# A change to a kernel

A Trainium2 kernel in raw Bass. Each change is traced through the code before it is run; then its result is given, and at the end why.

## The inputs

From the reference program:

~~~python
D_MODEL = 1024
BATCH = 1
SEQ = 256
DEPTH = 2
HEAD_DIM = 64
N_RET_HEADS = 6
N_ATTN_HEADS = 6
N_GMLP_GROUPS = 4
GMLP_GROUP_DIM = 64
RET_WIDTH = N_RET_HEADS * HEAD_DIM
ATTN_WIDTH = N_ATTN_HEADS * HEAD_DIM
GMLP_WIDTH = N_GMLP_GROUPS * GMLP_GROUP_DIM
MIX_WIDTH = RET_WIDTH + ATTN_WIDTH + GMLP_WIDTH
IN_PROJ_WIDTH = 4 * RET_WIDTH + 3 * ATTN_WIDTH + 2 * GMLP_WIDTH
RET_CHUNK = 128
GMLP_CHUNK = 128
DILATED_PATTERNS = ((128, 1), (512, 4), (2048, 16))
ROPE_THETA = 10000.0
FFN_HIDDEN = ((8 * D_MODEL + 3 * 256 - 1) // (3 * 256)) * 256
EPS = 1e-6
DEPTH_2 = 1
GRID_W = 64
CTX_LEN = 256
SSD_EXPAND = 2
D_INNER = SSD_EXPAND * D_MODEL
SSD_HEADDIM = 64
SSD_HEADS = D_INNER // SSD_HEADDIM
SSD_GROUPS = 4
SSD_STATE = 128
SSD_CONV = 5
SSD_CHUNK = 128
D_BC = SSD_GROUPS * SSD_STATE
D_XBC = D_INNER + 2 * D_BC
POOL_WINDOWS = (2, 4, 8, 16)
POOL_WIDTH = D_MODEL
POOL_GROUPS = len(POOL_WINDOWS)
POOL_GROUP_DIM = POOL_WIDTH // POOL_GROUPS
MOE_GROUPS = 4
def setup_inputs(seed=0):
    out = dict(first_inputs(seed))
    for name, value in second_inputs(seed + 1).items():
        if name != "x":
            out[name + "_2"] = value
    return out
def setup_inputs(seed=0):
    import zlib
    import numpy as np
    out = dict(_drawn_inputs(seed))
    spreads = {}
    factors = {'ctx_2': 8.0,
     'c_ctx_2': 8.0,
     'b_gate_2': 6.802,
     'conv_b_2': 57.187,
     'd_skip_2': 64.0,
     'ssd_norm_g_2': 5.235,
     'ln2_b_2': 2.971,
     'b_router_group_2': 20.561,
     'b_router_expert_2': 8.0}
    for name, (base, spread) in spreads.items():
        noise = np.random.default_rng([zlib.crc32(name.encode()), seed]).standard_normal(out[name].shape)
        drawn = base * np.exp(spread * noise) if base else spread * noise
        out[name] = __import__('jax').numpy.asarray(drawn.astype(out[name].dtype))
    for name, factor in factors.items():
        out[name] = (out[name] * factor).astype(out[name].dtype)
    return out
~~~

## The kernel

This version passes the check below. Parts that the changes do not touch are left out, as marked.

~~~python
import numpy as np
from contextlib import ExitStack, contextmanager
import concourse.bass as bass
from concourse import mybir
F32 = mybir.dt.float32
F32R = mybir.dt.float32r
I32 = mybir.dt.int32
ALU = mybir.AluOpType
ACT = mybir.ActivationFunctionType
AXX = mybir.AxisListType.X
P = 128
D = 1024
FF = 2816
NEG = -1e30
SLOT = 4096
# ... lines 16 to 29 left out
    out, at = {}, 0
# ... lines 31 to 34 left out
def constants():
# ... lines 36 to 62 left out
    cst = np.concatenate([np.asarray(c[n], np.float32) for n, _ in CST], axis=1)
    cst1 = np.concatenate([np.asarray(c[n], np.float32) for n, _ in CST1], axis=1)
# ... lines 65 to 77 left out
class Marks:
# ... lines 79 to 89 left out
    def at(self, *key):
        if self.final:
            return self.value[key]
        return None, 0
# ... lines 94 to 96 left out
    def then_inc(self, sem, step):
        if self.made is not None:
            self.made.then_inc(sem, step)
        self.engine.latest = (sem, self.engine.marks.count[id(sem)])
        return self
# ... lines 102 to 104 left out
    def wait_ge(self, sem, n):
        if self.e is not None and sem is not None and self.passed.get(id(sem), 0) < n:
            self.passed[id(sem)] = n
            self.e.wait_ge(sem, n)
# ... lines 109 to 145 left out
    def activation(self, o, i, f, **k):
        return self.do("activation", o, i, f, **k)
# ... lines 148 to 171 left out
def weights(A):
    units, quarters, first = [], [], {}
# ... lines 174 to 177 left out
    def begin(*key):
        first[key] = len(units), len(quarters)
# ... lines 180 to 203 left out
    def columns(key, w, c0, n):
        begin(key)
# ... lines 206 to 213 left out
    begin("merged")
# ... lines 215 to 234 left out
def program(nc, A, out):
    st = ExitStack()
    with st:
# ... lines 238 to 240 left out
        at = marks.at
        sig = lambda s, *keys: marks.up(s, 1, keys)
# ... lines 243 to 295 left out
        s_mm, s_turn = sem("matmul_done"), sem("turn_done")
        s_hi, s_act = sem("split_hi"), sem("act_done")
# ... lines 298 to 308 left out
        s_w = [[sem(f"expert{i}") for i in range(9)]] + [[sem(f"expert{r}_{i}") for i in range(8)] for r in range(1, ROUNDS)]
        s_round = [None] + [{e: sem(f"round{r}_{e}") for e in ("pe", "act", "dve")} for r in range(1, ROUNDS)]
        units, quarters, first, n1 = weights(A)
# ... lines 312 to 316 left out
        for n, (u, _, _, _) in enumerate(quarters):
# ... lines 318 to 322 left out
        def split_of(n):
            _, hi, lo = parts_of(n)
            a = quarters[n][2]
            return fold(hi, a), fold(lo, a)
        def by_vector(n):
# ... lines 328 to 332 left out
            if n_quarters1 <= n < first["merged",][1]:
# ... lines 334 to 397 left out
        ZS = view(25856, 2, 256)
        SQ = view(26368, 1, 256)[:, 0, :]
        GSA, GSB = view(0, 8, 256), fold(ring[:, SLOT:SLOT + 2048], 8)
        dcol, ghalf, bhalf = stat[:, 128:144], stat[:, 144:160], stat[:, 240:256]
# ... lines 402 to 442 left out
        steps = [(c, d) for c in range(16) for d in range(2)]
# ... lines 444 to 446 left out
        B = lambda *key: ps[:, bank_of[key], :]
# ... lines 448 to 474 left out
        def tensor(t):
            turn, frees = list(range(8)), [()] * 8
            def take(key, *free, hold=False):
                b = turn.pop(0)
                for k in frees[b]:
                    t.wait_ge(*at(*k))
                frees[b], bank_of[key] = free, b
                if not hold:
                    turn.append(b)
                return ps[:, b, :]
# ... lines 485 to 510 left out
            def layer(l):
# ... lines 512 to 531 left out
                def z_quarter(u, i):
# ... lines 533 to 546 left out
                    made.then_inc(*sig(s_mm, ("split_done", n), *([("z", l, u, 1)] if i == 3 else [])))
# ... lines 548 to 653 left out
                for x in range(4):
                    out_quarter(x, 0)
                    out_quarter(x, 1).then_inc(*sig(s_mm, ("split_done", n0 + x)))
# ... lines 657 to 673 left out
                for i in range(2):
                    for x in range(4, 8):
                        made = out_quarter(x, i)
                        if i:
                            made.then_inc(*sig(s_mm, ("split_done", n0 + x), *([("pr", l, 1)] if x == 7 else [])))
# ... lines 679 to 719 left out
                for m in range(2, 22):
                    bk = take(("up", l, m), ("ff", l, m))
                    for a in range(2):
# ... lines 723 to 726 left out
                        made.then_inc(*sig(s_mm, ("split_done", n), *([("up", l, m)] if a else [])))
# ... lines 728 to 742 left out
                for k in range(18):
# ... lines 744 to 746 left out
                    down(k, 1).then_inc(*sig(s_mm, ("split_done", n0 + k)))
# ... lines 748 to 751 left out
                for k in range(18, 22):
                    made = down(k, 1)
                    made.then_inc(*sig(s_mm, ("split_done", n0 + k), *([("dn", l, 1)] if k == 21 else [])))
# ... lines 755 to 767 left out
                    made.then_inc(*sig(s_turn, ("in", name, i, q)))
            def inputs_ready(name):
                for i in range(2):
                    for q in range(2):
                        t.wait_ge(*at("inh", name, i, q))
                        t.wait_ge(*at("inl", name, i, q))
            def chunk(o, n, s0, s1):
                wh, wl = split(n)
                for k in range(8):
                    made = mm3(fold(o[:, 0:256 * (s1 - s0)], s1 - s0), wh[:, k, :], wl[:, k, :], HHH[:, s0:s1, k, :], HHL[:, s0:s1, k, :], k == 0, k == 7)
                return made
            def convolution():
                q0 = first["dt",][1]
                inputs_ready("ctx")
                for n in range(4):
                    bk = take(("cv", n - 1), ("conv", n - 1) if n else ("cv", -1, "kept"), hold=True)
                    chunk(bk, q0 + n, 0, 1)
                    if n in (0, 2):
                        turn_in("seq", X, n // 2)
                inputs_ready("seq")
                bk = take(("dcol",), ("dcol",))
                t.wait_ge(*at("dskip_in"))
                t.matmul(bk[:, 0:16], C("half")[0:2, :], small[0:2, R_DSK:R_DSK + 16], True, True).then_inc(*sig(s_mm, ("dsk",)))
                def finished(n):
                    chunk(B("cv", n - 1)[:, 256:512], q0 + n, 1, 2).then_inc(*sig(s_mm, ("cv", n - 1), ("split_done", q0 + n)))
                    drop(("cv", n - 1))
                finished(0)
                for m in range(24):
                    c = 4 * CONV_UNITS[m // 4] + m % 4
                    if m < 3:
                        finished(m + 1)
                    else:
                        bk = take(("cv", m), ("conv", m))
                        chunk(bk if c < 20 else bk[:, 256:512], q0 + 1 + m, 0 if c < 20 else 1, 2).then_inc(*sig(s_mm, ("cv", m), ("split_done", q0 + 1 + m)))
                    if m >= 2:
                        to_tokens(m - 2)
                    if m == 1:
                        bk = take(("dtt",), ("dtraw",))
                        t.wait_ge(*at("cv", -1, "kept"))
# ... lines 807 to 825 stand in the diff
                    return
                bk = take(("tk", m), ("tk", m, "kept"))
                t.wait_ge(*at("silu", m))
                for i in range(2):
                    made = t.transpose(bk[:, tok(i)], TCS[m % 3][:, tok(i)], ident)
                if c < 16:
                    for i in range(2):
                        made = t.transpose(bk[:, tok(2 + i)], XST[:, c, tok(i)], ident)
                made.then_inc(*sig(s_turn, ("tk", m)))
            def dt_sums():
                bk = take(("dts",), ("wc",), ("acs",))
                t.wait_ge(*at("aa"))
                f_, r_ = slice(0, 32), slice(32, 64)
                for tile, d, terms in (
                        (0, f_, [("tgt", 0), ("ones", 1)]), (0, r_, [("tlt", 0)]),
                        (1, f_, [("tgt", 1)]), (1, r_, [("tlt", 1), ("ones", 0)]),
                        (2, f_, [("tle", 2)]), (2, r_, [("tge", 2), ("ones", 3)]),
                        (3, f_, [("tle", 3), ("ones", 2)]), (3, r_, [("tge", 3)])):
                    made = summed(bk[:, tile * 64 + d.start:tile * 64 + d.stop], [(C(n), AA[:, a, d]) for n, a in terms])
                made.then_inc(*sig(s_mm, ("dts",)))
            def state_sum(g):
                for d in range(2):
                    bk = take(("st", g, d), ("h0", g, d))
                    t.wait_ge(*at("xw", g, d))
                    for m in range(4, 8):
                        t.wait_ge(*at("tk", m, "kept"))
                    summed(bk, [(BCT[:, i, tok(g)], XW[:, d, i, :]) for i in range(2)]).then_inc(*sig(s_mm, ("st", g, d)))
            def scan():
                def c_by_b(g):
                    bk = take(("cb", g), ("mb", 8 * g + 7), hold=True)
                    for m in range(4, 12):
                        t.wait_ge(*at("silu", m))
                    for i in range(2):
                        made = t.matmul(bk[:, i * 256:(i + 1) * 256], BT[:, g, tok(i)], CT[:, g, :], True, True)
                    made.then_inc(*sig(s_mm, ("cb", g)))
                def carried(g, d, i):
                    bk = take(("yo", g, d, i), ("yo", g, d, i, "kept"))
                    t.wait_ge(*at("h0", g, d))
                    t.matmul(bk, CT[:, g, tok(i)], H0T[:, d, half(g)], True, True).then_inc(*sig(s_mm, ("yo", g, d, i)))
                def spread(n):
                    c, d = steps[n]
                    for e in range(2):
                        col = d * 32 + 2 * c + e
                        bk = take(("sp", n, e), ("ex", n, e))
                        t.wait_ge(*at("kr"))
                        t.wait_ge(*at("acsr", 0))
# ... lines 872 to 882 stand in the diff
                        take(("y", c), ("ysum", c), hold=True)
                    bk = B("y", c)
                    for e in range(2):
                        t.wait_ge(*at("mb", n))
                    late, early, _ = parts_in[d]
                    for x, (cols, o) in enumerate(((early, slice(0, 256)), (late, slice(128, 256))) if d == 0 else ((late, slice(0, 256)), (early, slice(0, 128)))):
                        for e in range(2):
                            h = 2 * c + e
                            made = t.matmul(bk[64 * e:64 * e + 64, o], XL[:, x if d == 0 else 1 - x, h * 64:h * 64 + 64], ED[n % 3][:, e, cols], d == 0 and x == 0, False)
                    made.then_inc(*sig(s_mm, ("ho", n)))
                    if d == 0:
                        return
                    g = c // 4
                    for i in range(2):
                        t.wait_ge(*at("yo", g, 1, i, "sum"))
                        made = t.matmul(bk[:, tok(i)], YO[g % 2][:, i, tok(c % 4)], ident, False, i == 1)
                    made.then_inc(*sig(s_mm, ("y", c)))
                    drop(("y", c))
                c_by_b(0)
                for d in range(2):
                    for i in range(2):
                        carried(0, d, i)
                spread(0)
                spread(1)
                for n in range(32):
                    g, x = divmod(n, 8)
                    if x == 0 and g:
# ... lines 910 to 916 stand in the diff
                    if g < 3 and x == 6:
                        c_by_b(g + 1)
                drop(("cb", 3))
            def two_chunks(n, key, free, src):
                bk = take(key, *free)
                for a in range(2):
                    wh, wl = split(n + a)
                    for k in range(8):
                        hi, lo = src(k)
                        made = mm3(bk[:, a * 256:(a + 1) * 256], wh[:, k, :], wl[:, k, :], hi, lo, k == 0, k == 7)
                    made.then_inc(*sig(s_mm, ("split_done", n + a), *([key] if a else [])))
            def gates():
                n0 = first["u",][1]
                for u in range(2):
                    bks = [take(("u", u, i), ("u", u, i, "kept"), hold=True) for i in range(2)]
                    for a in range(4):
                        wh, wl = split(n0 + 4 * u + a)
                        for i in range(2):
                            for k in range(2):
                                kk = 2 * a + k
                                made = mm3(bks[i], HHH[:, 1, kk, tok(i)], HHL[:, 1, kk, tok(i)], wh[:, k, :], wl[:, k, :], kk == 0, kk == 7)
                            if a == 3 and i == 0:
                                made.then_inc(*sig(s_mm, ("u", u, 0)))
                        made.then_inc(*sig(s_mm, ("split_done", n0 + 4 * u + a), *([("u", u, 1)] if a == 3 else [])))
                    drop(("u", u, 0), ("u", u, 1))
                bk = take(("ss",), ("ss", "kept"))
                t.wait_ge(*at("sacc", 15))
                t.matmul(bk[:, 0:256], ones, SACC, True, True).then_inc(*sig(s_mm, ("ss",)))
                def pooled():
                    for c2 in range(4):
                        bk = take(("df", c2), ("df", c2, "kept"))
                        t.wait_ge(*at("pm_in"))
                        for u in range(2):
                            for i in range(2):
                                t.wait_ge(*at("u", u, i, "kept"))
                        for a in range(2):
                            c = 2 * c2 + a
                            made = summed(bk[:, a * 256:(a + 1) * 256], [(U[:, i, tok(c)], PM[:, c2 * 2 + i, :]) for i in range(2)])
                        made.then_inc(*sig(s_mm, ("df", c2)))
# ... lines 956 to 968 left out
                for u in range(4):
# ... lines 970 to 974 left out
                    for a in range(2):
                        for h in range(2):
# ... lines 977 to 981 left out
                            made.then_inc(*sig(s_mm, ("split_done", n), *([("ba", u)] if a and h else [])))
# ... lines 983 to 997 left out
                for k in range(8):
# ... lines 999 to 1001 left out
                    if k < 4:
                        out_quarter(k, 1).then_inc(*sig(s_mm, ("split_done", n0 + k)))
# ... lines 1004 to 1110 left out
        def scalar(s):
            made_hi = [0]
            def hi_to(n):
                while made_hi[0] < min(n, len(quarters)):
                    k = made_hi[0]
                    raw, hi, _ = parts_of(k)
                    s.wait_ge(*at("raw", quarters[k][0]))
                    if k >= 4:
                        s.wait_ge(*at("split_done", k - 4))
                    s.activation(hi, raw, ACT.Copy).then_inc(*sig(s_hi, ("hi", k)))
                    made_hi[0] += 1
            def squared_sum(key, x, h, col):
                if h in junk:
                    s.wait_ge(*junk[h])
                s.activation(JUNK[:, h, :], x, ACT.Square, scale=1.0 / 32, accum_out=stat[:, col:col + 1]).then_inc(*sig(s_act, key))
# ... lines 1126 to 1135 left out
            def norm_scaled(j, i):
# ... lines 1137 to 1143 left out
                for k in range(4):
                    made = s.activation(HTR[:, 4 + k, tok(i)], B("xt", j, i, 1)[:, tok(k)], ACT.Identity, scale=gcol(g + 4 + k, 1))
# ... lines 1146 to 1150 left out
            def silu_copies(o, bk, cuts, key):
                for a, b, f in cuts:
                    made = s.activation(o[:, a:b], bk[:, a:b], f)
                made.then_inc(*sig(s_act, key))
            def layer(l):
# ... lines 1156 to 1166 left out
                def exps(h):
                    pp = PP[:, h % 2, :]
                    s.wait_ge(*at("nm", l, h))
                    for i, (c0, n) in enumerate(((0, 128), (128, 256))):
                        made = s.activation(pp[:, c0:c0 + n], pp[:, c0:c0 + n], ACT.Exp, bias=stat[:, 28 + 2 * h + i:29 + 2 * h + i], scale=0.125,
# ... lines 1172 to 1186 left out
                def squared(name, o, x):
                    s.wait_ge(*at("gs", l, name))
# ... lines 1189 to 1282 left out
            def turn_in(name, i, which, z):
                c = tok(i)
                for q in (1, 0):
                    if q:
                        s.wait_ge(*at("in", name, i, q))
                        for k in range(4):
                            f = 4 + k
                            made = s.activation(HH[:, z, f, c], B("in", name, i, q)[:, tok(k)], ACT.Identity, scale=modc_mul(f, 1, which), bias=modc_add(f, 1, which))
# ... lines 1291 to 1293 left out
                        s.wait_ge(*at("in", name, i, q, "made"))
                    if name == "seq":
                        for n in of_unit[n1 - 3]:
                            s.wait_ge(*at("hi", n))
                            s.wait_ge(*at("lo", n))
                    s.activation(HHH[:, z, 4 * q:4 * q + 4, c], HH[:, z, 4 * q:4 * q + 4, c], ACT.Copy).then_inc(*sig(s_act, ("inh", name, i, q)))
            def convolution():
                q0 = n1q
                for i in range(2):
                    turn_in("seq", i, 0, 1)
                def centred(m, c):
                    i, s0 = c % 2, 0 if c < 20 else 1
                    s.wait_ge(*at("cv", m))
                    if m >= 2:
                        s.wait_ge(*at("silu", m - 2))
                    s.activation(CA[:, i, s0:2, :], B("cv", m)[:, s0 * 256:512].rearrange("p (a b) -> p a b", b=256), ACT.Identity,
                                 scale=colT[:, 1, 48 + c:49 + c]).then_inc(*sig(s_act, ("centre", m)))
                def activate(m):
                    c = 4 * CONV_UNITS[m // 4] + m % 4
                    i = c % 2
                    dst = XST[:, c, :] if c < 16 else BT[:, c - 16, :] if c < 20 else CT[:, c - 20, :]
                    s.wait_ge(*at("conv", m))
                    if c < 20:
                        if m >= 3 and 4 * CONV_UNITS[(m - 3) // 4] + (m - 3) % 4 < 20:
                            s.wait_ge(*at("tk", m - 3))
                        s.activation(TCS[m % 3], CA[:, i, 0, :], ACT.Silu, bias=gcol(40 + c, 1))
                    s.activation(dst, CA[:, i, 1, :], ACT.Silu, bias=gcol(40 + c, 1)).then_inc(*sig(s_act, ("silu", m)))
                s.wait_ge(*at("cv", -1))
                s.activation(DTT, B("cv", -1)[0:64, :], ACT.Copy).then_inc(*sig(s_act, ("cv", -1, "kept")))
                for m in range(24):
                    hi_to(q0 + 1 + m + 4)
                    c = 4 * CONV_UNITS[m // 4] + m % 4
                    centred(m, c)
                    if m:
                        activate(m - 1)
                    if m >= 2:
                        to_tokens(m - 2)
                    if m == 1:
                        s.wait_ge(*at("dt0"))
# ... lines 1333 to 1353 stand in the diff
                if c >= 20 or c % 2:
                    return
                s.wait_ge(*at("tk", m))
                dst = XC[:, :, tok(c)] if c < 16 else BCT[:, :, tok(c - 16)]
                made = s.activation(dst, fold(B("tk", m)[:, 0:256], 2), ACT.Copy)
                if c < 16:
                    made = s.activation(XL[:, :, tok(c)], fold(B("tk", m)[:, 256:512], 2), ACT.Copy)
                made.then_inc(*sig(s_act, ("tk", m, "kept")))
            def state_kept(g):
                s.wait_ge(*at("st", g, 0))
                s.wait_ge(*at("xw", g, 0))
                s.wait_ge(*at("xw", g, 1))
                s.activation(H0T[:, 0, half(g)], B("st", g, 0), ACT.Copy).then_inc(*sig(s_act, ("h0", g, 0)))
            def scan():
                q0 = first["merged",][1]
                s.wait_ge(*at("st", 3, 0))
                s.wait_ge(*at("st", 3, 1))
                s.activation(KR, cst[:, 0:704], ACT.Copy).then_inc(*sig(s_act, ("kr",)))
                def exps(n):
                    c, d = steps[n]
                    late, early, _ = parts_in[d]
                    if n == 0:
                        s.wait_ge(*at("tk", 23))
                    if n >= 3:
                        s.wait_ge(*at("ho", n - 3))
                    for e in range(2):
                        col = d * 32 + 2 * c + e
                        bk = B("sp", n, e)
                        s.wait_ge(*at("sp", n, e))
                        s.activation(ED[n % 3][:, e, late], bk[:, late], ACT.Exp, bias=NACS[:, 1, col:col + 1])
                        s.activation(ED[n % 3][:, e, early], bk[:, early], ACT.Exp, bias=NACS[:, 0, col:col + 1]).then_inc(*sig(s_act, ("ex", n, e)))
                def normed(c):
                    s.wait_ge(*at("yz", c))
                    if c:
                        if c > 1:
                            s.wait_ge(*at("sacc", c - 1))
                        s.activation(SQ, XST[:, c, :], ACT.Square, scale=0.5).then_inc(*sig(s_act, ("sq", "g", c)))
                    else:
                        s.activation(SACC, XST[:, c, :], ACT.Square, scale=0.5).then_inc(*sig(s_act, ("sq", "g", c)))
                    for d in range(2):
# ... lines 1394 to 1399 stand in the diff
                for n, (c, d) in enumerate(steps):
                    hi_to(q0 + n + 4)
                    if n + 2 < 32:
# ... lines 1403 to 1417 stand in the diff
                n0 = first["u",][1]
                for u in range(2):
                    for a in range(4):
                        hi_to(n0 + 4 * u + a + 4)
                    s.wait_ge(*at("u", u, 0))
                    s.activation(U[:, 0, half(u)], B("u", u, 0), ACT.Copy).then_inc(*sig(s_act, ("u", u, 0, "kept")))
                    if u == 0:
                        s.wait_ge(*at("y", 15))
                        for k in range(2):
                            s.dma_start(PW_(4 * k, 4), A["pool_w_2"][0].rearrange("g (k p) d -> p (g k) d", p=P)[:, 4 * k:4 * k + 4, :]).then_inc(
                                *landed(s_pw[k], ("pw_in", k)))
                        s.wait_ge(*at("mb", 31))
                        expert_load(s, 0, 0)
                s.wait_ge(*at("u", 1, 1))
                s.dma_start(PM, A["poolm"].rearrange("p (a b) -> p a b", a=8)).then_inc(*landed(s_pm, ("pm_in",)))
                n0 = first["branch_a",][1]
                hi_to(n0 + 4)
                s.wait_ge(*at("yz", 15))
                s.wait_ge(*at("sacc", 15))
                expert_load(s, 0, 1)
                s.wait_ge(*at("ss", "kept"))
                s.activation(RBC, RBC, ACT.Sqrt).then_inc(*sig(s_act, ("rb",)))
                for n in range(4):
                    hi_to(n0 + n + 4)
                for c2 in (0, 2):
                    s.wait_ge(*at("df", c2))
                    s.activation(DF[:, 2 * c2:2 * c2 + 2, :], fold(B("df", c2), 2), ACT.Copy).then_inc(*sig(s_act, ("df", c2, "kept")))
                for n in range(4, 8):
                    hi_to(n0 + n + 4)
                for g in range(4):
                    s.wait_ge(*at("yp", g, "kept"))
                for c in (0, 4):
                    made = s.activation(YPH(c, 4), YP[:, c:c + 4, :], ACT.Copy)
                made.then_inc(*sig(s_act, ("yph",)))
                hi_to(first["branch_b",][1] + 4)
                n0 = first["branch_b",][1]
                for u in range(4):
                    for a in range(2):
                        hi_to(n0 + 2 * u + a + 4)
# ... lines 1457 to 1472 left out
            def routing():
                for i in range(2):
                    for q in range(2):
                        if q or i == 0:
                            s.wait_ge(*at("hm", i, q))
                            for k in range(4):
                                f = 24 + 4 * q + k
                                made = s.activation(HM[:, 4 * q + k, tok(i)], B("hm", i, q)[:, tok(k)], ACT.Identity,
                                                    scale=modc_mul(f, 1, 0), bias=modc_add(f, 1, 0))
# ... lines 1482 to 1486 left out
            def experts(r, s_done):
                def gather(p):
# ... lines 1489 to 1492 left out
                    for k in range(4):
                        f = 28 + k
                        made = s.activation(HG[:, i, 4 + k, :], B("hg", r, p, 1)[:, tok(k)], ACT.Identity, scale=modc_mul(f, 1, 0), bias=modc_add(f, 1, 0))
# ... lines 1496 to 1532 left out
        def vector(v):
            made_lo = [0]
            def lo_to(n):
                while made_lo[0] < min(n, len(quarters)):
                    k = made_lo[0]
                    made_lo[0] += 1
                    if by_vector(k):
                        raw, hi, lo = parts_of(k)
                        v.wait_ge(*at("hi", k))
                        if k >= 4:
                            v.wait_ge(*at("split_done", k - 4))
# ... lines 1544 to 1648 left out
            def layer(l):
# ... lines 1650 to 1784 left out
                def gated(m):
                    i = m % 2
                    v.wait_ge(*at("fs", l, m))
                    if m >= 2:
                        v.wait_ge(*at("acl", l, m - 2))
                    then(v.tensor_tensor(ACR[:, i, :], FT[:, i, :], B("up", l, m)[:, 256:512], ALU.mult), ("ff", l, m))
                for m in range(2):
                    gated(m)
                for m in range(2, 22):
                    for a in range(2):
                        lo_to(first["up", l, m][1] + a + 4)
                    gated(m)
# ... lines 1797 to 1886 left out
                then(made, ("tk", m, "kept"))
            def tokens_kept(g):
                c0 = 4 * g
                m0 = 4 * CONV_UNITS.index(g)
                for m in range(m0, m0 + 4):
                    v.wait_ge(*at("tk", m, "kept"))
            def state_weights(g):
                tokens_kept(g)
                v.wait_ge(*at("wc", "made"))
                if g:
                    v.wait_ge(*at("st", g - 1, 0))
                for i in range(2):
                    made = v.tensor_tensor(XW[:, 0, i, :].rearrange("p (a b) -> p a b", b=64), XC[:, i, half(g)].rearrange("p (a b) -> p a b", b=64),
                                           bc(WC[:, i, g * 8:g * 8 + 8], 64), ALU.mult)
                then(made, ("xw", g, 0))
            def state_kept(g):
                v.wait_ge(*at("st", g, 1))
                v.wait_ge(*at("xw", g, 1))
                then(v.copy(H0T[:, 1, half(g)], B("st", g, 1)), ("h0", g, 1))
            def convolution():
                for i in range(2):
                    turn_in("seq", i, 0, 1)
                v.wait_ge(*at("dsk"))
                then(v.copy(dcol, B("dcol")[:, 0:16]), ("dcol",))
                soft = soft_plus()
                for m in range(24):
                    c = 4 * CONV_UNITS[m // 4] + m % 4
                    i, s0 = c % 2, 0 if c < 20 else 1
                    weight = lambda k: colT[:, 1, k * 24 + c:k * 24 + c + 1]
                    lo_to(n_quarters1 + 1 + m + 4)
                    v.wait_ge(*at("centre", m))
                    rows_of = B("cv", m)[:, s0 * 256:512].rearrange("p (a b) -> p a b", b=256)
                    for k in (0, 1, 3, 4):
                        a, b = max(0, 2 - k), 256 - max(0, k - 2)
                        ca = CA[:, i, s0:2, a:b]
                        then(v.stt(ca, rows_of[:, :, a + k - 2:b + k - 2], weight(k), ca, ALU.mult, ALU.add), *([("conv", m)] if k == 4 else []))
                        if k < 4:
                            v.wait_ge(*v.latest)
                    if m >= 2:
# ... lines 1926 to 1938 stand in the diff
                            v.copy(ACS[:, :, 64 * i:64 * i + 64], fold(B("dts")[:, 128:256], 2))
# ... lines 1940 to 1946 stand in the diff
                            made = v.tensor_tensor(ACSR[rs, :], B("acst")[rs, 0:384] if z % 2 else B("acst")[rs, 128:512], ACSR[rs, :], ALU.subtract)
# ... lines 1948 to 1957 stand in the diff
                def weights_of(n):
                    c, d = steps[n]
                    late, early, _ = parts_in[d]
                    bk = B("cb", c // 4)
                    v.wait_ge(*at("cb", c // 4))
                    for e in range(2):
                        col = d * 32 + 2 * c + e
                        v.wait_ge(*at("ex", n, e))
                        for z, cols, w in ((3, late, cb_in[d][0]), (2, early, cb_in[d][1])):
                            x = ED[n % 3][:, e, cols]
                            made = v.stt(x, x, DT[:, z, col:col + 1], bk[:, w], ALU.mult, ALU.mult)
                    then(made, ("mb", n))
                def carried(g, d, i):
                    v.wait_ge(*at("yo", g, d, i))
                    v.wait_ge(*at("eac"))
                    if g >= 2 and d == 0:
                        v.wait_ge(*at("y", 4 * g - 5))
                    if g and d:
                        v.wait_ge(*at("yo", g - 1, 1, i, "sum"))
                    if g == 0:
                        v.wait_ge(*at("silu", 23))
                        v.wait_ge(*at("tk", 23))
                        v.wait_ge(*at("st", 3, 0))
                        v.wait_ge(*at("st", 3, 1))
                    o = YOT[:, i, :] if d else YO[g % 2][:, i, :]
                    then(v.tensor_tensor(fold(o, 8), fold(B("yo", g, d, i), 8), bc(EAC[:, i, d * 32 + 8 * g:d * 32 + 8 * g + 8], 64), ALU.mult), ("yo", g, d, i, "kept"))
                def gated(c):
                    v.wait_ge(*at("zt", c))
                    then(v.stt(ZS[:, c % 2, :], ZS[:, c % 2, :], 1.0, B("zs", c)[:, 0:256], ALU.add, ALU.mult), ("zs", c, "kept"))
                def summed(c):
                    x = XST[:, c, :]
                    v.wait_ge(*at("y", c))
                    then(v.stt(x, x, dcol[:, c:c + 1], B("y", c)[:, 0:256], ALU.mult, ALU.add), ("ysum", c))
                    v.wait_ge(*v.latest)
                    then(v.tensor_tensor(x, x, ZS[:, c % 2, :], ALU.mult), ("yz", c))
                def low(c):
                    v.wait_ge(*at("xsh", c))
# ... lines 1995 to 2000 stand in the diff
                weights_of(0)
                for n, (c, d) in enumerate(steps):
                    g, x = divmod(n, 8)
                    lo_to(first["merged",][1] + n + 4)
                    if n + 1 < 32:
                        weights_of(n + 1)
# ... lines 2007 to 2013 stand in the diff
                        carried(g + 1, *divmod(x - 2, 2))
                summed(15)
                low(15)
            def gates():
                lo_to(first["u",][1] + 4)
                n0 = first["u",][1]
                for u in range(2):
                    for a in range(4):
                        lo_to(n0 + 4 * u + a + 4)
                    v.wait_ge(*at("u", u, 1))
                    then(v.copy(U[:, 1, half(u)], B("u", u, 1)), ("u", u, 1, "kept"))
                n0 = first["branch_a",][1]
                lo_to(n0 + 4)
                v.wait_ge(*at("ss"))
                then(v.tensor_scalar(RBC, B("ss")[:, 0:256], 1.0 / 2048, 1e-5, ALU.mult, ALU.add), ("ss", "kept"))
                v.wait_ge(*at("rb"))
                then(v.reciprocal(RBC, RBC))
                v.wait_ge(*v.latest)
                for c in range(8):
                    lo_to(n0 + 4 + c // 2)
                    then(v.stt(GSA[:, c, :], GSA[:, c, :], 1.0, RBC, ALU.add, ALU.mult), ("ga", c))
                for c2 in (1, 3):
                    v.wait_ge(*at("df", c2))
                    then(v.copy(DF[:, 2 * c2:2 * c2 + 2, :], fold(B("df", c2), 2)), ("df", c2, "kept"))
                for u in range(4):
                    for a in range(4):
                        lo_to(n0 + 4 * u + a + 4)
                    if u == 1:
                        for g in range(4):
                            v.wait_ge(*at("yp", g))
                            then(v.tensor_tensor(YP[:, 2 * g:2 * g + 2, :], fold(B("yp", g), 2), bc(gcol(80 + 2 * g, 2), 256), ALU.mult), ("yp", g, "kept"))
                    v.wait_ge(*at("ba", u))
                    v.wait_ge(*at("ga", 2 * u + 1))
                    v.wait_ge(*at("df", 3))
                    then(v.tensor_tensor(MT[:, 2 * u:2 * u + 2, :], GSA[:, 2 * u:2 * u + 2, :], fold(B("ba", u), 2), ALU.mult), ("ba", u, "kept"))
                n0 = first["branch_b",][1]
                for u in range(4):
                    for a in range(2):
                        lo_to(n0 + 2 * u + a + 4)
# ... lines 2053 to 2055 left out
                    v.wait_ge(*at("gs", 15, "kept"))
                    v.wait_ge(*v.latest)
                    then(v.stt(MX, GSB[:, 2 * u:2 * u + 2, :], 1.0, fold(B("bb", u), 2), ALU.add, ALU.mult), ("bb", u, "kept"))
# ... lines 2059 to 2271 left out
        def gpsimd(g):
            made_lo = [0]
            def lo_to(n):
                while made_lo[0] < min(n, len(quarters)):
                    k = made_lo[0]
                    made_lo[0] += 1
                    if not by_vector(k):
                        raw, hi, lo = parts_of(k)
                        g.wait_ge(*at("hi", k))
                        if k >= 4:
                            g.wait_ge(*at("split_done", k - 4))
# ... lines 2283 to 2309 left out
            def layer(l):
# ... lines 2311 to 2318 left out
                for k in range(28):
# ... lines 2320 to 2332 left out
                    if k == 26:
                        g.wait_ge(*at("gm1", l, "gmlp"))
                        then(g.tensor_tensor(gmlp, gmlp, bc(cols(96, 4), 64), ALU.subtract), ("gs", l, "gmlp"))
# ... lines 2336 to 2339 left out
                then(g.tensor_tensor(ret, ret, bc(cols(64, 6), 64), ALU.subtract), ("gs", l, "ret"))
# ... lines 2341 to 2413 left out
            q0 = first["merged",][1]
# ... lines 2415 to 2428 left out
            for n, (c, d) in enumerate(steps):
# ... lines 2430 to 2470 left out
        def sync(y):
            sent = [0]
            def load(n):
                for _ in range(n):
# ... lines 2475 to 2541 left out
        def _(e):
            tensor(Engine(marks, "pe", e))
        @block.scalar
        def _(e):
            scalar(Engine(marks, "act", e))
        @block.vector
        def _(e):
            vector(Engine(marks, "dve", e))
        @block.gpsimd
        def _(e):
            gpsimd(Engine(marks, "pool", e))
        @block.sync
        def _(e):
# ... lines 2555 to 2575 left out
~~~

## The check

Each version is built for the chip and then run in the instruction-level simulator with its race detector on. The run must end, and the outputs must be finite and agree with the reference within bounds. A version can fail by a data race, a semaphore race, a deadlock, NaN or inf, wrong values, a read of memory that it has not written, or a refusal by the build. The simulator fills memory that was never written with NaN and refuses most reads of bytes that still belong to an earlier tile. The race detector takes semaphore waits and drains, with what follows from them, as order. Queue order serves between TensorE's matmuls and transposes, except in the row-tile case below; on another engine it does not order a compute instruction's write after an earlier compute instruction's read, whatever the distance. It also counts as data races, when nothing orders them, two engines on one PSUM bank and 32-partition quadrant, reads included; two matmuls from different row tiles of one tiling mode into one bank and quadrant; and two Pool instructions in which different Q7 cores both read or both write the same 16 partitions, the cores being counted from each operand's start partition. A wait on an engine's compute instruction covers its earlier compute instructions. Most reads of SBUF or PSUM bytes last written under another tensor's name are refused, padding included.

## Change 1, to the kernel above

~~~diff
--- before.py
+++ after.py
@@ -807,19 +807,26 @@
                         for i in range(4):
                             made = t.transpose(bk[:, i * 64:(i + 1) * 64], DTT[:, tok(i)], ident[0:64, 0:64])
                         made.then_inc(*sig(s_turn, ("dtt",)))
-                    if m == 7:
+                    if m == 9:
                         dt_sums()
-                    if m == 8:
+                    if m == 10:
                         bk = take(("acst",), ("acsr", 0), ("acsr", 1))
                         t.wait_ge(*at("acs"))
                         for i in range(4):
                             made = t.transpose(bk[:, tok(i)], ACS[:, i % 2, :], ident)
                         made.then_inc(*sig(s_turn, ("acst_t",)))
-                    if m in (14, 18, 22):
-                        state_sum((m - 14) // 4)
+                    if m in (15, 19, 23):
+                        state_sum((m - 15) // 4)
                 to_tokens(22)
+                projected(0)
                 to_tokens(23)
+                projected(1)
                 state_sum(3)
+            def projected(n):
+                c, d = steps[n]
+                key = ("gs", c) if d else ("zs", c)
+                bk = take(key, (*key, "kept"))
+                chunk(bk, first["merged",][1] + n, 1, 2).then_inc(*sig(s_mm, key, ("split_done", first["merged",][1] + n)))
             def to_tokens(m):
                 c = 4 * CONV_UNITS[m // 4] + m % 4
                 if c >= 20:
@@ -872,11 +879,6 @@
                         t.wait_ge(*at("acsr", 1))
                         t.matmul(bk[:, 0:384], selr[:, col:col + 1].to_broadcast([P, P]), ACSR, True, False)
                         t.matmul(bk[:, parts_in[d][2]], identr, negr[d], False, True).then_inc(*sig(s_mm, ("sp", n, e)))
-                def projected(n):
-                    c, d = steps[n]
-                    key = ("gs", c) if d else ("zs", c)
-                    bk = take(key, (*key, "kept"))
-                    chunk(bk, first["merged",][1] + n, 1, 2).then_inc(*sig(s_mm, key, ("split_done", first["merged",][1] + n)))
                 def head_out(n):
                     c, d = steps[n]
                     if d == 0:
@@ -910,7 +912,8 @@
                         drop(("cb", g - 1))
                     if n + 2 < 32:
                         spread(n + 2)
-                    projected(n)
+                    if n >= 2:
+                        projected(n)
                     head_out(n)
                     if g < 3 and 2 <= x < 6:
                         carried(g + 1, *divmod(x - 2, 2))
@@ -1333,21 +1336,22 @@
                         s.wait_ge(*at("alog_in"))
                         s.activation(SPX[:, 1, :], SPX[:, 0, :], ACT.Exp).then_inc(*sig(s_act, ("dt1",)))
                         s.activation(small[:, R_ALOG:R_ALOG + 64], small[:, R_ALOG:R_ALOG + 64], ACT.Exp).then_inc(*sig(s_act, ("alog",)))
-                    if m == 7:
+                    if m == 9:
                         s.wait_ge(*at("dts"))
                         s.activation(WC[:, :, :], fold(B("dts")[:, 0:128], 2), ACT.Exp).then_inc(*sig(s_act, ("wc",)))
-                    if m == 8:
+                    if m == 10:
                         s.wait_ge(*at("acst_t"))
                         for z in range(4):
                             rs = slice(32 * z, 32 * z + 32)
                             made = s.activation(ACSR[rs, :], B("acst")[rs, 0:384] if z % 2 else B("acst")[rs, 128:512], ACT.Copy)
                         made.then_inc(*sig(s_act, ("acsr", 0)))
                         s.activation(EAC, ACS[:, :, 0:64], ACT.Exp).then_inc(*sig(s_act, ("eac",)))
-                    if m in (14, 18, 22):
-                        state_kept((m - 14) // 4)
+                    if m in (16, 20):
+                        state_kept((m - 16) // 4)
                 activate(23)
                 to_tokens(22)
                 to_tokens(23)
+                state_kept(2)
                 state_kept(3)
             def to_tokens(m):
                 c = 4 * CONV_UNITS[m // 4] + m % 4
@@ -1394,6 +1398,19 @@
                         for i in range(2):
                             s.wait_ge(*at("yo", c // 4, d, i))
                     s.activation(xsh(c), XST[:, c, :], ACT.Identity, scale=ghalf[:, c:c + 1]).then_inc(*sig(s_act, ("xsh", c)))
+                def gate_kept(c, d):
+                    if d == 0:
+                        s.wait_ge(*at("zs", c))
+                        if c >= 2:
+                            s.wait_ge(*at("yz", c - 2))
+                        s.activation(ZS[:, c % 2, :], B("zs", c)[:, 0:256], ACT.Tanh, scale=0.5).then_inc(*sig(s_act, ("zt", c)))
+                    else:
+                        s.wait_ge(*at("gs", c))
+                        s.wait_ge(*at("halves"))
+                        o = GSA[:, c, :] if c < 8 else GSB[:, c - 8, :]
+                        s.activation(o, B("gs", c)[:, 0:256], ACT.Tanh, scale=0.5, bias=bhalf[:, c:c + 1]).then_inc(*sig(s_act, ("gs", c, "kept")))
+                gate_kept(0, 0)
+                gate_kept(0, 1)
                 hi_to(q0 + 4)
                 exps(0)
                 exps(1)
@@ -1403,15 +1420,8 @@
                         exps(n + 2)
                     if d and c:
                         normed(c - 1)
-                    if d == 0:
-                        s.wait_ge(*at("zs", c))
-                        if c >= 2:
-                            s.wait_ge(*at("yz", c - 2))
-                        s.activation(ZS[:, c % 2, :], B("zs", c)[:, 0:256], ACT.Tanh, scale=0.5).then_inc(*sig(s_act, ("zt", c)))
-                    else:
-                        s.wait_ge(*at("gs", c))
-                        o = GSA[:, c, :] if c < 8 else GSB[:, c - 8, :]
-                        s.activation(o, B("gs", c)[:, 0:256], ACT.Tanh, scale=0.5, bias=bhalf[:, c:c + 1]).then_inc(*sig(s_act, ("gs", c, "kept")))
+                    if c:
+                        gate_kept(c, d)
                 hi_to(first["u",][1] + 4)
                 normed(15)
             def gates():
@@ -1926,13 +1936,13 @@
                         to_tokens(m - 2)
                     if m == 1:
                         next(soft)
-                    if m in (2, 3, 4):
-                        for _ in range(4):
+                    if 2 <= m < 8:
+                        for _ in range(2):
                             next(soft, None)
-                    if m == 5:
+                    if m == 8:
                         for _ in soft:
                             pass
-                    if m == 7:
+                    if m == 9:
                         v.wait_ge(*at("wc"))
                         v.wait_ge(*at("dts"))
                         for i in range(2):
@@ -1940,7 +1950,7 @@
                         then(v.tensor_scalar(NACS, fold(B("dts")[:, 128:256], 2), -1.0, None, ALU.mult), ("acs",))
                         v.wait_ge(*v.latest)
                         then(v.tensor_tensor(WC, WC, DT[:, 0:2, :], ALU.mult), ("wc", "made"))
-                    if m == 8:
+                    if m == 10:
                         v.wait_ge(*at("acsr", 0))
                         for z in (2, 3):
                             rs = slice(32 * z, 32 * z + 32)
@@ -1948,10 +1958,11 @@
                         then(made, ("acsr", 1))
                     if m in (13, 17, 21):
                         state_weights(0 if m == 13 else (m - 13) // 4)
-                    if m in (14, 18, 22):
-                        state_kept((m - 14) // 4)
+                    if m in (16, 20):
+                        state_kept((m - 16) // 4)
                 to_tokens(22)
                 to_tokens(23)
+                state_kept(2)
                 state_weights(3)
                 state_kept(3)
             def scan():
@@ -1995,6 +2006,7 @@
                     then(v.stt(XSL[:, c, :], XST[:, c, :], ghalf[:, c:c + 1], xsh(c), ALU.mult, ALU.subtract), ("xsl", c))
                 v.tensor_scalar(ghalf, gcol(64, 16), 0.5, None, ALU.mult)
                 then(v.tensor_scalar(bhalf, gcol(88, 16), 0.5, None, ALU.mult), ("halves",))
+                gated(0)
                 for d in range(2):
                     for i in range(2):
                         carried(0, d, i)
@@ -2007,7 +2019,7 @@
                     if d == 0:
                         if c:
                             summed(c - 1)
-                        gated(c)
+                            gated(c)
                     elif c:
                         low(c - 1)
                     if g < 3 and 2 <= x < 6:
~~~

### Trace

1. Hunks in order.
- Tensor, convolution: `dt_sums` m 7→9, `acst` 8→10, `state_sum` 14/18/22→15/19/23; `projected(0)` follows `to_tokens(22)` and `projected(1)` follows `to_tokens(23)`. They touch PSUM banks through `take`, and `split_done`, `zs`, `gs`.
- Tensor, scan: the old `projected` definition goes; the loop calls it only for n >= 2.
- Scalar, convolution: `WC` exp at 9, `ACSR`/`EAC` at 10, `state_kept` at 16 and 20, then (2) and (3) after the loop.
- Scalar, scan: `gate_kept(0,0)` and `gate_kept(0,1)` precede `hi_to(q0 + 4)`; the loop gates only `if c`. `halves` gains a wait.
- Vector: `soft` is spread over m 2..8; `acs` 9, `acsr` 10, `state_kept` 16/20/after; `gated(0)` precedes `carried`.

2. Softplus steps. Old: three trips of four, the rest at m=5. New: six trips of two, the rest at m=8. Both give 12 steps and then a drain, so the order of the steps is unchanged. `aa` is thus made at vector m=8 at the latest. Tensor waits for it in `dt_sums` at m=9, after issuing `cv` 9 and `tk` 7. Does vector m=8 need something that tensor issues later? It needs `centre` 8, hence `cv` 8, already issued. The generator body is left out; every printed scalar stage it meets (`dt0`, `dt1`, `alog`) is at scalar m=1. No cycle appears.

3. The m=9 and m=10 pair. Tensor makes `dts`; scalar m=9 waits `dts` and writes `WC`; vector m=9 waits `wc`, then makes `acs` and `wc made`. Scalar's earlier `activate(8)` waits `conv` 8, which vector makes before draining `soft`. At m=10 tensor waits `acs`, scalar waits `acst_t`, vector waits `acsr` 0. All three engines moved by the same two trips. `state_weights(0)` at 13 still follows `wc made`.

4. Convolution banks, naming them b0..b7 so that `cv` 3 has b6 and the rotation then runs b1, b0, b3, b4, b2, b7, b5 (the start is relative, earlier takes being left out). `dts` takes b7 at m=9 after `conv` 6. `acst` takes b6 at m=10 after `conv` 7. At m=15 `cv` 15 reuses b7, waiting `wc` and `acs`; `st` 0,0 takes b6, waiting `acsr` 0 and 1; `st` 0,1 takes b1 after `conv` 11. At m=19 `cv` 19 needs b6 and so `h0` 0,0, made at scalar m=16; `tk` 17 needs b1 and so `h0` 0,1, made at vector m=16. Those need `st` 0, from tensor m=15.
At m=23 `cv` 23 needs `h0` 1,0 and `tk` 21 needs `h0` 1,1, both from trip 20, which needs `st` 1 from m=19. The counts leave slack, so no cycle closes.

5. State weights. `v.wait_ge(*at("st", g - 1, 0))` guards the rewrite of `XW`: g=1 at vector m=17 needs `st` 0 (tensor 15); g=2 at 21 needs `st` 1 (19); g=3 after the loop needs `st` 2 (23). Vector's `state_kept(2)` waits `st` 2,1, also issued at tensor m=23, before anything that awaits vector's `xw` 3,0. The order `state_kept(2)`, `state_weights(3)`, `state_kept(3)` therefore matches tensor's.

6. Tail of the tensor convolution. `tk` 22 takes b7 (`conv` 21), `zs` 0 takes b5 (`tk` 19 kept), `tk` 23 takes b6 (`conv` 22), `gs` 0 takes b1 (`tk` 20 kept), `st` 3 takes b0 (`conv` 23) and b3 (`tk` 21 kept). Each freeing instruction waits only on earlier tensor work.

7. Are the split weights there for `projected(0)`? One `dt` quarter and 24 more put `merged` at q0+25, by the tensor loop's indices `q0 + 1 + m`. Scalar's `hi_to(q0 + 1 + m + 4)` at m=23 reaches below q0+28, so hi of merged quarters 0, 1 and 2 exists before the loop ends. Vector's `lo_to` has the same bound. The remaining lo parts belong to Pool, and its lines around `q0 = first["merged",][1]` are left out. If Pool made lo of quarter 0 only after a state weight awaiting `tk` 23, `projected(0)` would stand ahead of its own input. No printed line shows that order; it stays a residual risk.

8. Start of scan, banks b4 b2 b7 b5 b6 b1 b0 b3. `c_by_b(0)` holds b4 after `h0` 2,0. `carried` takes b2 (`h0` 2,1), b7 (`tk` 22), b5 and b6. b5 held `zs` 0, so tensor waits `("zs", 0, "kept")`, made by vector's `gated(0)`. Does vector reach it? It comes right after `halves`, before `carried`, and waits `zt` 0; scalar's `gate_kept(0, 0)` needs `st` 3 and `zs` 0 only. `spread(0)` takes b1, waiting `gs` 0 kept: scalar's second gate waits `gs` and `halves`, both made without scan work from tensor. Had `gated(0)` stayed in the loop, vector's `carried` would have waited on `yo` 0,1,0 behind b5; the move avoids that cycle.

9. Scan trips. n=0: `spread(2)` gets b7 and b5 after `yo` kept; `y` 0 holds b6. n=1: `spread(3)` gets b1 and b0, then `y` 0 is dropped. n=2: `spread(4)` b3, b2; `zs` 1 b7 after `ex` 2,0; `y` 1 b5; `carried` b1. n=3: `spread(5)` b0 and b6, the latter after `ysum` 0 from vector n=2, which needs `y` 0. n=6: `spread(8)` needs `zs` 2 kept (vector n=4) and `yo` 1,1,0 kept; `cb` 1 holds b7 after `gs` 2 kept (scalar n=5). n=8: `cb` 0 releases b4; n=10 repeats the arrangement of n=2. Each waited mark comes from a trip at or below the one tensor has fed.

10. New early writes. `ZS[:, 0, :]` is written by scalar after waits on `st` 3,0 and 3,1, with `xw` 3,0 and 3,1 passed in `state_kept(3)`. The tensor mark covers all earlier tensor reads, and through `silu` 23 before `tk` 23 also scalar's own reads of `CA`. Vector work up to `xw` 3,0 is covered. `GSA[:, 0, :]` additionally waits `halves`, which covers vector through `state_kept(3)` and also provides `bhalf`; previously that came through `mb`. Exact neighbours in the views are left out, but instructions using dead convolution tiles lie before these waits.

11. Duplicates and omissions. Tensor skips n 0 and 1, scalar gates c=0 once, vector's `gated(c)` sits under `if c`. Each of `zs`, `gs`, `zt` and the kept marks is raised once per c, and the quarters are consumed in index order. `gated(0)` waits `zt` 0 before touching `ZS` or the bank, so scalar and vector do not meet there. No new operand kind appears: scalar and vector read PSUM and write SBUF, as the Trainium skill's PSUM page allows.

12. Weighing. No printed line closes a cycle or leaves an access open. The riskiest new access is tensor's reuse of the bank of `zs` 0 for `carried`, closed by `gated(0)` ahead of vector's `carried`; the unseen Pool order for lo of the first merged quarter comes next, as a possible hang. The forecast is that the version passes.

Verdict before the run: it passes the check (chance of passing: 83 in 100).

### Result

The version passed the check. It also gave the right result on a Trainium2 chip.

## Why change 1 passed

A near version deadlocked:

~~~text
DeadlockException: Deadlock detected!
simulate(): machine quiescent with 66 timeline(s) still parked — deadlock:
  core 0 I-14730: parked on SemWait { wait: SyncWait { sync_type: semaphore, id: 100, ant_name: Some("matmul_done"), wait_mode: sem_ge_imm, wait_value: Some(339), wait_reg: None }, receive_overhead_ns: 8 }
  core 0 I-17402: parked on SemWait { wait: SyncWait { sync_type: semaphore, id: 100, ant_name: Some("matmul_done"), wait_mode: sem_ge_imm, wait_value: Some(337), wait_reg: None }, receive_overhead_ns: 7 }
[cut]
~~~

From that version to this one:

~~~diff
--- before.py
+++ after.py
@@ -1399,4 +1399,17 @@
                             s.wait_ge(*at("yo", c // 4, d, i))
                     s.activation(xsh(c), XST[:, c, :], ACT.Identity, scale=ghalf[:, c:c + 1]).then_inc(*sig(s_act, ("xsh", c)))
+                def gate_kept(c, d):
+                    if d == 0:
+                        s.wait_ge(*at("zs", c))
+                        if c >= 2:
+                            s.wait_ge(*at("yz", c - 2))
+                        s.activation(ZS[:, c % 2, :], B("zs", c)[:, 0:256], ACT.Tanh, scale=0.5).then_inc(*sig(s_act, ("zt", c)))
+                    else:
+                        s.wait_ge(*at("gs", c))
+                        s.wait_ge(*at("halves"))
+                        o = GSA[:, c, :] if c < 8 else GSB[:, c - 8, :]
+                        s.activation(o, B("gs", c)[:, 0:256], ACT.Tanh, scale=0.5, bias=bhalf[:, c:c + 1]).then_inc(*sig(s_act, ("gs", c, "kept")))
+                gate_kept(0, 0)
+                gate_kept(0, 1)
                 hi_to(q0 + 4)
                 exps(0)
@@ -1408,13 +1421,6 @@
                     if d and c:
                         normed(c - 1)
-                    if d == 0:
-                        s.wait_ge(*at("zs", c))
-                        if c >= 2:
-                            s.wait_ge(*at("yz", c - 2))
-                        s.activation(ZS[:, c % 2, :], B("zs", c)[:, 0:256], ACT.Tanh, scale=0.5).then_inc(*sig(s_act, ("zt", c)))
-                    else:
-                        s.wait_ge(*at("gs", c))
-                        o = GSA[:, c, :] if c < 8 else GSB[:, c - 8, :]
-                        s.activation(o, B("gs", c)[:, 0:256], ACT.Tanh, scale=0.5, bias=bhalf[:, c:c + 1]).then_inc(*sig(s_act, ("gs", c, "kept")))
+                    if c:
+                        gate_kept(c, d)
                 hi_to(first["u",][1] + 4)
                 normed(15)
@@ -2001,4 +2007,5 @@
                 v.tensor_scalar(ghalf, gcol(64, 16), 0.5, None, ALU.mult)
                 then(v.tensor_scalar(bhalf, gcol(88, 16), 0.5, None, ALU.mult), ("halves",))
+                gated(0)
                 for d in range(2):
                     for i in range(2):
@@ -2013,5 +2020,5 @@
                         if c:
                             summed(c - 1)
-                        gated(c)
+                            gated(c)
                     elif c:
                         low(c - 1)
~~~

The easiest break is the bank rotation at the start of `scan`. With `projected(0)` and `projected(1)` moved ahead, a recount puts `zs` 0 in the bank that `carried(0, 1, 0)` takes, and `gs` 0 in the bank that `spread(0)` takes first. `take` makes tensor wait for `("zs", 0, "kept")`, then `("gs", 0, "kept")`, on its in-order stream.

The near version made those marks inside the scan loops. Vector's `gated(0)` came after its `carried` calls, one of which waits `yo` 0,1,0. Scalar's tanh for `zs` 0 came after `exps(0)`, which waits `sp` 0,0. Tensor could issue neither until the bank was freed, so the three engines waited in a ring.

The message fits: `matmul_done` 337 and 339 are parked. In tensor's order `yo` 0,1,0, `yo` 0,1,1 and `sp` 0,0 are successive increments, so 337 and 339 are likely vector's and scalar's waits.

`gate_kept(0, 0)`, `gate_kept(0, 1)` and `gated(0)` now run before those waits and need only conv-phase work, the early projections and `halves`. The rule comes from the code: a bank's freeing mark must not depend on work queued behind the `take` that waits for it.

The trace in hindsight. Step 8 decided it: it placed `zs` 0 and `gs` 0 in the banks wanted next and named the cycle that `gated(0)` avoids, which the near run confirms. Its bank counts, and those of steps 4 and 6, recount correctly.

Step 9 is false in "n=10 repeats the arrangement of n=2": `zs` 1 takes the bank of `sp` 2,0, while `zs` 5 at n=10 takes that of `zs` 4, if `drop` returns a bank to the tail (its body is left out). The pass does not depend on it.

The result settles step 7's doubt over Pool's left-out order for the low parts, and step 2's over the left-out softplus body, as regards hanging.

To carry over. When a PSUM producer moves earlier in a rotating bank order, recount which later `take` inherits its bank, and check that every engine frees it before waiting on work behind that `take`.
